# A change to a kernel

A Trainium2 kernel in Tile for eight cores. Each change is traced through the code before it is run; then its result is given, and at the end why.

## The inputs

From the reference program:

~~~python
D_MODEL = 2048
BATCH = 1
SEQ = 512
DEPTH = 1
MEM_LEN = 256
NORM_EPS = 1e-6
DA_HEADS = 8
DA_QK_DIM = 64
DA_V_DIM = 2 * DA_QK_DIM
DA_WIDTH = DA_HEADS * DA_V_DIM
Q_BLOCK = 128
HG_HEADS = 8
HG_DK = 128
HG_DV = 128
HG_WIDTH = HG_HEADS * HG_DV
HG_CHUNK = 64
MIX_WIDTH = DA_WIDTH + HG_WIDTH
DA_Q_COLS = DA_HEADS * 2 * DA_QK_DIM
DA_K_COLS = DA_HEADS * 2 * DA_QK_DIM
DA_V_COLS = DA_WIDTH
HG_KEY_COLS = HG_HEADS * HG_DK
HG_VAL_COLS = HG_HEADS * HG_DV
IN_SIZES = (DA_Q_COLS, DA_K_COLS, DA_V_COLS, HG_KEY_COLS, HG_KEY_COLS, HG_VAL_COLS, HG_VAL_COLS)
IN_COLS = sum(IN_SIZES)
IN_SPLITS = tuple(int(v) for v in np.cumsum(IN_SIZES)[:-1])
REL_BUCKETS = 32
REL_MAX_DIST = 128
CX_HEADS = 4
CX_HEAD_DIM = 128
CX_WIDTH = CX_HEADS * CX_HEAD_DIM
FFN_HIDDEN = ((8 * D_MODEL // 3 + 255) // 256) * 256
kernel_name = "hymba_style_diffattn_hgrn2_hybrid"
~~~

The reference program's inputs, by name, type and shape, before any split over the cores:

~~~text
x: bfloat16 [1, 512, 2048]
mem: bfloat16 [1, 256, 2048]
w_in: bfloat16 [1, 2048, 7168]
w_out: bfloat16 [1, 2048, 2048]
w_cq: bfloat16 [1, 2048, 512]
w_ckv: bfloat16 [1, 2048, 1024]
w_co: bfloat16 [1, 512, 2048]
w_ffn_in: bfloat16 [1, 2048, 11264]
w_ffn_out: bfloat16 [1, 5632, 2048]
mix_pre_g: bfloat16 [1, 2048]
mix_post_g: bfloat16 [1, 2048]
cross_pre_g: bfloat16 [1, 2048]
cross_post_g: bfloat16 [1, 2048]
mem_norm_g: bfloat16 [1, 2048]
ffn_pre_g: bfloat16 [1, 2048]
ffn_post_g: bfloat16 [1, 2048]
da_subln_g: bfloat16 [1, 128]
hg_onorm_g: bfloat16 [1, 128]
lambda_q1: bfloat16 [1, 64]
lambda_k1: bfloat16 [1, 64]
lambda_q2: bfloat16 [1, 64]
lambda_k2: bfloat16 [1, 64]
hg_lb_logits: bfloat16 [1, 1024]
rel_bias: bfloat16 [32, 8]
~~~

## The kernel

This version passes the check below.

~~~python
import numpy as np
import ml_dtypes
from concourse import mybir
import concourse.bass as bass
BF = mybir.dt.bfloat16
F32 = mybir.dt.float32
H16 = mybir.dt.float16
I16 = mybir.dt.int16
A = mybir.AluOpType
F = mybir.ActivationFunctionType
AX = mybir.AxisListType
G8 = [list(range(8))]
ALL = ("core_a", "core_b", "hbm")
NEG = -1.0e30
EPS = 1e-6
SLOT = {3: 0, 4: 1, 0: 2, 1: 3, 2: 4, 5: 5, 6: 6}
BANKS = {"pa": 4, "pm": 2, "pf": 2}
LEVELS = (64, 32, 16, 8, 4, 2, 1)
def input_shard_spec():
    return {
        "w_ckv": (None, None, ALL),
        "w_ffn_out": (None, ALL, None),
    }
def _bucket(d):
    if d < 16:
        return d
    v = 16 + int(np.float32(np.log(np.float32(d) / np.float32(16))) / np.float32(np.log(128 / 16)) * np.float32(16))
    return min(v, 31)
def _consts():
    p = np.arange(128)
    ident = np.eye(128, dtype=np.float32)
    anti = ident[::-1].copy()
    sel = np.zeros((2, 128, 32), np.float32)
    for tl in range(2):
        for q in range(128):
            sel[tl, q, 16 * tl + q % 16] = 1.0
    bfc = np.concatenate([ident, anti, sel[0], sel[1]], axis=1).astype(ml_dtypes.bfloat16)
    hfc = np.concatenate([ident, sel[0], sel[1]], axis=1).astype(np.float16)
    msum = (p[:, None] % 32 == p[None, :] % 32).astype(np.float32) / 2048.0
    msum2 = (p[:, None] % 64 == p[None, :] % 64).astype(np.float32) / 2048.0
    msum16 = (p[:, None] % 16 == p[None, :] % 16).astype(np.float32) / 2048.0
    f32c = np.concatenate([msum2, msum, msum16], axis=1)
    blob = np.concatenate([hfc.view(np.int16), bfc.view(np.int16), f32c.view(np.int16)], axis=1)
    onehot = np.zeros((33, 640), np.float32)
    for y in range(640):
        d = 511 - y
        if d >= 0:
            onehot[_bucket(d), y] = 8.0
        else:
            onehot[32, y] = 1.0
    onehot = onehot.astype(ml_dtypes.bfloat16)
    masks = np.zeros((128, 8, 128), np.int16)
    s = p[:, None]
    t = p[None, :]
    for li, b in enumerate(LEVELS):
        same = (s // (2 * b)) == (t // (2 * b))
        masks[:, li, :] = same & ((s // b) % 2 == 0) & ((t // b) % 2 == 1)
    masks[:, 7, :] = s == t
    return blob, onehot, masks
def kernel(tc, ins, outs):
    nc = tc.nc
    x = ins["x"][0]
    mem = ins["mem"][0]
    w_in = ins["w_in"][0]
    w_out = ins["w_out"][0]
    w_cq = ins["w_cq"][0]
    w_ckv = ins["w_ckv"][0]
    w_co = ins["w_co"][0]
    w_fi = ins["w_ffn_in"][0]
    w_fo = ins["w_ffn_out"][0]
    out = outs[0][0]
    blob, onehot, masks = _consts()
    d_blob = nc.inline_tensor(blob, name="c_blob")
    d_oh = nc.inline_tensor(onehot, name="c_oh")
    d_mask = nc.inline_tensor(masks, name="c_mask")
    d_v = nc.dram_tensor("bias_v", [8, 640], BF)
    d_x2 = nc.dram_tensor("x2_rows", [128, 512], F32)
    pid = nc.sync.partition_id()
    pidg = nc.gpsimd.partition_id()
    with (
        tc.sbuf_pool(name="cst", bufs=1) as cst,
        tc.sbuf_pool(name="wts", bufs=1) as wts,
        tc.sbuf_pool(name="ra", bufs=1) as ra,
        tc.sbuf_pool(name="rb", bufs=1) as rbp,
        tc.sbuf_pool(name="rx", bufs=1) as rx,
        tc.sbuf_pool(name="rw", bufs=1) as rw,
        tc.sbuf_pool(name="rh", bufs=1) as rh,
        tc.sbuf_pool(name="ry", bufs=1) as ry,
        tc.sbuf_pool(name="rz", bufs=1) as rz,
        tc.sbuf_pool(name="act", bufs=1) as act,
        tc.sbuf_pool(name="rot", bufs=2) as rot,
        tc.psum_pool(name="psum", bufs=1) as psp,
        tc.manual_schedule(engines={mybir.EngineType.SP}),
    ):
        def ps(shape, dt=F32, tag="pa"):
            return psp.tile(shape, dt, name=tag, tag=tag, bufs=BANKS[tag])
        nc.scalar.preload_act_table_set("natural_log_exp_and_others")
        epst = cst.tile([128, 1], F32, name="epst")
        nc.vector.memset(epst[:], EPS)
        qz = rh.tile([128, 7, 512], H16, name="qz", offset=0)
        kz = rh.tile([128, 7, 512], H16, name="kz", offset=7168)
        at_in = act.tile([128, 4, 128], H16, name="at_in")
        nc.vector.memset(qz[:], 0.0)
        nc.vector.memset(kz[:], 0.0)
        nc.vector.memset(at_in[:], 0.0)
        xo = rw.tile([128, 1024], BF, name="xo", offset=0)
        xsrc = x[bass.ds(pid * 64, 64), :]
        nc.sync.dma_start(out=xo[:], in_=bass.AP(xsrc.tensor, xsrc.offset, [[1024, 2], [2048, 64], [1, 1024]]))
        mo = rw.tile([128, 512], BF, name="mo", offset=2048)
        msrc = mem[bass.ds(pid * 32, 32), :]
        gmix = cst.tile([16, 128], BF, name="gmix")
        nc.scalar.dma_start(out=gmix[:], in_=ins["mix_pre_g"][0].rearrange("(k p) -> k p", p=128))
        cb = cst.tile([128, 1280], I16, name="cb")
        nc.scalar.dma_start(out=cb[:], in_=d_blob[:])
        chf = cb[:, 0:192].bitcast(H16)
        cbf = cb[:, 192:512].bitcast(BF)
        cf = cb[:, 512:1280].bitcast(F32)
        msum2, msum, msum16 = cf[:, 0:128], cf[:, 128:256], cf[:, 256:384]
        gm4 = cst.tile([4, 512], BF, name="gm4")
        nc.gpsimd.dma_start(out=gm4[:], in_=ins["mem_norm_g"][0].rearrange("(c n) -> c n", c=4))
        g48 = cst.tile([32, 128], BF, name="g48")
        for n, nm in enumerate(("cross_pre_g", "ffn_pre_g")):
            nc.gpsimd.dma_start(out=g48[16 * n : 16 * n + 16, :], in_=ins[nm][0].rearrange("(k p) -> k p", p=128))
        oh = cst.tile([33, 640], BF, name="oh")
        nc.gpsimd.dma_start(out=oh[:], in_=d_oh[:])
        rb = cst.tile([33, 8], BF, name="rb")
        nc.vector.memset(rb[32:33, :], NEG)
        nc.gpsimd.dma_start(out=rb[0:32, :], in_=ins["rel_bias"][:, :])
        lamv = cst.tile([128, 4, 64], BF, name="lamv")
        for n, nm in enumerate(("lambda_q1", "lambda_k1", "lambda_q2", "lambda_k2")):
            nc.gpsimd.dma_start(out=lamv[:, n, :], in_=ins[nm][0:1, :].broadcast_to([128, 64]))
        gv = cst.tile([128, 2, 128], BF, name="gv")
        nc.gpsimd.dma_start(out=gv[:, 0, :], in_=ins["da_subln_g"][0:1, :].broadcast_to([128, 128]))
        nc.gpsimd.dma_start(out=gv[:, 1, :], in_=ins["hg_onorm_g"][0:1, :].broadcast_to([128, 128]))
        ident = cbf[:, 0:128]
        anti = cbf[:, 128:256]
        sel = (cbf[:, 256:288], cbf[:, 288:320])
        ident16 = chf[:, 0:128]
        sel16 = (chf[:, 128:160], chf[:, 160:192])
        win = ra.tile([128, 16, 7, 128], BF, name="win", offset=0)
        wv = w_in.rearrange("(k p) (g c) -> p k g c", p=128, g=7)
        last_win = []
        def sync_dep(inst, on, cls="Sync"):
            tc.add_manual_dep(inst.ins, on.ins.name, mybir.DependencyInfo(getattr(mybir.DependencyClass, cls), mybir.DependencyReason.DATA), reason="order")
        chain = []
        def paced(inst, depth):
            if len(chain) >= depth:
                sync_dep(inst, chain[-depth])
            chain.append(inst)
        def load_win(gs):
            for k in range(0, 16, 4):
                for g in gs:
                    last_win[:] = last_win + [nc.sync.dma_start(out=win[:, k : k + 4, SLOT[g], :], in_=wv[:, k : k + 4, g, bass.ds(pid * 128, 128)])]
        load_win((3, 4))
        nc.sync.dma_start(out=mo[:], in_=bass.AP(msrc.tensor, msrc.offset, [[512, 4], [2048, 32], [1, 512]]))
        def sigmoid(dst, src):
            nc.scalar.activation(dst, src, F.Abs)
            nc.scalar.activation(dst, dst, F.Exp, scale=-1.0)
            nc.scalar.activation(dst, dst, F.Ln, bias=1.0)
            nc.vector.scalar_tensor_tensor(dst, src, 0.0, dst, A.min, A.subtract)
            nc.scalar.activation(dst, dst, F.Exp)
        def rsqrt_cols(dst, src, n, mul=1.0):
            nc.scalar.activation(dst, src, F.Ln, bias=epst[:], scale=mul)
            nc.scalar.activation(dst, dst, F.Exp, scale=-0.5)
        xst = cst.tile([128, 2], F32, name="xst")
        xjk = rw.tile([128, 1024], BF, name="xjk", offset=4096)
        nc.scalar.activation(xjk[:, 0:512], xo[:, 0:512], F.Square, accum_out=xst[:, 0:1])
        nc.vector.scalar_tensor_tensor(xjk[:, 512:1024], xo[:, 512:1024], 1.0, xo[:, 512:1024], A.mult, A.mult, accum_out=xst[:, 1:2])
        rps = ps([128, 1])
        for j in range(2):
            nc.tensor.matmul(rps[:], lhsT=msum2, rhs=xst[:, j : j + 1], start=j == 0, stop=j == 1)
        rx_ = cst.tile([128, 1], F32, name="rx_")
        rsqrt_cols(rx_[:], rps[:], 1)
        gT = cst.tile([128, 4, 16], F32, name="gT")
        gm_ps = ps([128, 16], BF)
        nc.tensor.transpose(gm_ps[:], gmix[:], ident[0:16, 0:16])
        nc.vector.tensor_copy(gT[:, 0, :], gm_ps[:])
        xh = xo[:].bitcast(H16)
        xsend = rw.tile([128, 8, 2, 64], H16, name="xsend", offset=6144)
        xT = [rbp.tile([128, 8, 512], H16, name=f"xT{q}", offset=8192 * q) for q in range(2)]
        for q in range(2):
            nc.vector.tensor_scalar(xh[:, 512 * q : 512 * q + 512], xo[:, 512 * q : 512 * q + 512], rx_[:], None, A.mult)
        for q in range(2):
            tp = ps([128, 4, 2, 64], H16)
            for kk in range(4):
                nc.tensor.transpose(tp[:, kk].rearrange("p c t -> p (c t)"), xh[:, 512 * q + 128 * kk : 512 * q + 128 * kk + 128], ident16)
            gap = gT[:, 0, :].rearrange("p (c k) -> p k c", c=2)[:, 4 * q : 4 * q + 4].unsqueeze(3).broadcast_to([128, 4, 2, 64])
            xready = nc.vector.tensor_mul(xsend[:, 4 * q : 4 * q + 4], tp[:], gap)
        with tc.collective(replica_groups=G8, stream="x", shared_outs=[xT[0][:], xT[1][:]], sems=2) as cc:
            incs = []
            for q in range(2):
                src = xsend[:, 4 * q : 4 * q + 4].rearrange("p k c t -> p (k c t)")
                incs.append(cc.remote_dma_broadcast_einops(xT[q][:], src, remote_sem=cc.sems[q], repeat="R p f -> S p R f"))
            for q in range(2):
                cc.wait_inc(cc.sems[q], incs[q], acquire=[xT[q][:]])
        gT_ps = ps([128, 48], BF)
        gm4v = gm4[:].rearrange("c (p k) -> c k p", k=4)
        for k in range(4):
            nc.tensor.transpose(gT_ps[:, 4 * k : 4 * k + 4], gm4v[:, k], ident[0:4, 0:4])
        nc.tensor.transpose(gT_ps[:, 16:48], g48[:], ident[0:32, 0:32])
        nc.vector.tensor_copy(gT[:, 1, :].rearrange("p (c k) -> p k c", c=4), gT_ps[:, 0:16].rearrange("p (k c) -> p k c", k=4))
        nc.vector.tensor_copy(gT[:, 2:4, :], gT_ps[:, 16:48].rearrange("p (a k) -> p a k", a=2))
        def xk(n):
            q, kk, c = n // 8, (n // 2) % 4, n % 2
            return 8 * c + 4 * q + kk, xT[q][:].rearrange("p R (k c t) -> p k c R t", k=4, c=2)[:, kk, c]
        load_win((0, 1))
        sync_dep(last_win[8], xready)
        vps = ps([8, 512])
        vps2 = ps([8, 128])
        nc.tensor.matmul(vps[:], lhsT=rb[:], rhs=oh[:, 0:512], start=True, stop=True)
        nc.tensor.matmul(vps2[:], lhsT=rb[:], rhs=oh[:, 512:640], start=True, stop=True)
        vsb = cst.tile([8, 640], BF, name="vsb")
        nc.vector.tensor_copy(vsb[:, 0:512], vps[:])
        nc.vector.tensor_copy(vsb[:, 512:640], vps2[:])
        nc.gpsimd.dma_start(out=d_v[:, :], in_=vsb[:])
        tr = cst.tile([128, 512], BF, name="tr")
        row = d_v[bass.ds(pidg, 1), 0:512]
        win_ap = bass.AP(row.tensor, row.offset, [[1, 128], [1, 512]])
        nc.gpsimd.dma_start(out=tr[:], in_=win_ap)
        load_win((2, 5, 6))
        mst = cst.tile([128, 1], F32, name="mst")
        nc.scalar.activation(xjk[:, 0:512], mo[:], F.Square, accum_out=mst[:])
        mps = ps([128, 1])
        nc.tensor.matmul(mps[:], lhsT=msum, rhs=mst[:], start=True, stop=True)
        rm_ = cst.tile([128, 1], F32, name="rm_")
        rsqrt_cols(rm_[:], mps[:], 1)
        mh = mo[:].bitcast(H16)
        nc.vector.tensor_scalar(mh, mo[:], rm_[:], None, A.mult)
        msend = rw.tile([128, 512], H16, name="msend", offset=8192)
        memT = rx.tile([128, 8, 512], H16, name="memT", offset=0)
        tp = ps([128, 4, 4, 32], H16, tag="pm")
        mhv = mh.rearrange("r (p k) -> r k p", k=4)
        for kk in range(4):
            nc.tensor.transpose(tp[:, kk].rearrange("p c t -> p (c t)"), mhv[:, kk], ident16)
        gap = gT[:, 1, :].rearrange("p (c k) -> p k c", c=4).unsqueeze(3).broadcast_to([128, 4, 4, 32])
        nc.vector.tensor_mul(msend[:].rearrange("p (k c t) -> p k c t", k=4, c=4), tp[:], gap)
        with tc.collective(replica_groups=G8, stream="m", shared_outs=[memT[:]], sems=1) as cc:
            inc = cc.remote_dma_broadcast_einops(memT[:], msend[:], remote_sem=cc.sems[0], repeat="R p f -> S p R f")
            mem_trigger = cc.last_trigger
            cc.wait_inc(cc.sems[0], inc, acquire=[memT[:]])
        mask = cst.tile([128, 8, 128], I16, name="mask")
        nc.sync.dma_start(out=mask[:], in_=d_mask[:])
        wckv = wts.tile([128, 16, 128], BF, name="wckv", offset=0)
        nc.sync.dma_start(out=wckv[:].rearrange("p (c k) n -> p c (k n)", c=4), in_=w_ckv.rearrange("(c p k) n -> p c (k n)", c=4, k=4))
        wo = rw.tile([128, 2, 2048], BF, name="wo", offset=16384)
        for b in range(2):
            nc.sync.dma_start(out=wo[:, b, :], in_=w_out[bass.ds(pid * 128 + 1024 * b, 128), :])
        wcq = rw.tile([128, 16, 512], BF, name="wcq", offset=0)
        for k in range(0, 16, 4):
            paced(nc.sync.dma_start(out=wcq[:, k : k + 4, :], in_=w_cq.rearrange("(k p) c -> p k c", p=128)[:, k : k + 4, :]), 3)
        xres = []
        for h in range(2):
            t = act.tile([128, 512], BF, name=f"xres{h}")
            row = x[bass.ds(pid * 16 + 256 * h, 1), :]
            for c in range(4):
                src = bass.AP(row.tensor, row.offset + 512 * c, [[128 * 2048, 2], [2048, 16], [1, 512]])
                nc.sync.dma_start(out=t[32 * c : 32 * c + 32, :], in_=src)
            xres.append(t)
        gpost = {}
        for nm in ("mix_post_g", "cross_post_g", "ffn_post_g"):
            t = cst.tile([128, 512], BF, name=nm)
            g = ins[nm][0:1, :]
            nc.sync.dma_start(out=t[:], in_=bass.AP(g.tensor, g.offset, [[512, 4], [0, 32], [1, 512]]))
            gpost[nm] = t
        qk_mm = {}
        def proj_T(g, R0=0, R1=8):
            p = ps([128, 8, 64], tag="pf")
            for n in range(16):
                k, xv = xk(n)
                mm = nc.tensor.matmul(p[:, R0:R1], lhsT=win[:, k, SLOT[g], :], rhs=xv[:, R0:R1], start=n == 0, stop=n == 15)
            qk_mm[R0 // 4] = mm
            return p[:, R0:R1].rearrange("p R t -> p (R t)")
        pf = proj_T(3)
        az = rh.tile([128, 512], F32, name="az", offset=16384)
        nc.scalar.activation(az[:], pf, F.Abs)
        nc.scalar.activation(az[:], az[:], F.Exp, scale=-1.0)
        nc.scalar.activation(az[:], az[:], F.Ln, bias=1.0)
        lf = rh.tile([128, 512], F32, name="lf", offset=18432)
        lf_op = nc.vector.scalar_tensor_tensor(lf[:], pf, 0.0, az[:], A.min, A.subtract)
        bc = rh.tile([128, 512], F32, name="bc", offset=20480)
        nc.vector.tensor_tensor_scan(bc[:], lf[:], lf[:], 0.0, A.add, A.bypass)
        nc.scalar.activation(az[:], lf[:], F.Exp)
        kh = rh.tile([128, 512], H16, name="kh", offset=22528)
        nc.vector.tensor_scalar(kh[:], az[:], -1.0, 1.0, A.mult, A.add)
        pq = proj_T(4)
        qh = rh.tile([128, 512], H16, name="qh", offset=23552)
        nc.scalar.activation(qh[:], pq, F.Copy)
        lsc = cst.tile([128, 2, 64], F32, name="lsc")
        lsum = cst.tile([128, 2], F32, name="lsum")
        for m in range(2):
            lam_op = nc.vector.scalar_tensor_tensor(lsc[:, m, :], lamv[:, 2 * m, :], 1.0, lamv[:, 2 * m + 1, :], A.mult, A.mult, accum_out=lsum[:, m : m + 1])
            sync_dep(lam_op, lf_op, "NoSync")
        lexp = cst.tile([128, 2], F32, name="lexp")
        nc.scalar.activation(lexp[:], lsum[:], F.Exp)
        nlam = cst.tile([128, 1], F32, name="nlam")
        nc.vector.tensor_sub(nlam[:], lexp[:, 1:2], lexp[:, 0:1])
        nc.vector.tensor_scalar(nlam[:], nlam[:], -0.2, None, A.add)
        gda = cst.tile([128, 128], F32, name="gda")
        lam_op = nc.vector.tensor_scalar(gda[:], gv[:, 0, :], 0.8, None, A.mult)
        ghg = cst.tile([128, 128], F32, name="ghg")
        sync_dep(lam_op, lf_op, "NoSync")
        lam_op = nc.vector.tensor_copy(ghg[:], gv[:, 1, :])
        sync_dep(lam_op, lf_op, "NoSync")
        qd = rh.tile([128, 512], H16, name="qd", offset=24576)
        kd = rh.tile([128, 512], H16, name="kd", offset=25600)
        def qk_half(h):
            for g, dst in ((0, qd), (1, kd)):
                p = proj_T(g, 4 * h, 4 * h + 4)
                nc.scalar.activation(dst[:, 256 * h : 256 * h + 256], p, F.Copy)
        vig = act.tile([128, 4, 384], H16, name="vig")
        sg = act.tile([128, 4, 128], F32, name="sg")
        def proj_tok(i):
            p = ps([128, 384], tag="pf")
            for n in range(16):
                k, xv = xk(n)
                for a in range(2):
                    nc.tensor.matmul(p[64 * a : 64 * a + 64, :], lhsT=xv[:, 2 * i + a], rhs=win[:, k, 4:7, :], start=n == 0, stop=n == 15, skip_group_check=True)
            nc.scalar.activation(vig[:, i, :], p[:], F.Copy)
        pool_ops = []
        def level_ops(b, lo, n, qdst, kdst):
            v = bc[:, lo : lo + 2 * b * n].rearrange("p (n b) -> p n b", b=2 * b)
            if b == 256:
                dd = rh.tile([128, 512], F32, name="ddx", offset=16384)
                ee = rh.tile([128, 512], F32, name="eex", offset=18432)
            else:
                dd = rot.tile([128, 256], F32, name="dd", bufs=2)
                ee = rot.tile([128, 256], F32, name="ee", bufs=2)
            dv = dd[:, 0 : 2 * b * n].rearrange("p (n b) -> p n b", b=2 * b)
            pool_ops.append(nc.gpsimd.tensor_sub(dv, v, v[:, :, b - 1 : b].broadcast_to([128, n, 2 * b])))
            ev = ee[:, 0 : 2 * b * n].rearrange("p (n b) -> p n b", b=2 * b)
            nc.scalar.activation(ev[:, :, 0:b], dv[:, :, 0:b], F.Exp, scale=-1.0)
            nc.scalar.activation(ev[:, :, b : 2 * b], dv[:, :, b : 2 * b], F.Exp)
            qv = qh[:, lo : lo + 2 * b * n].rearrange("p (n b) -> p n b", b=2 * b)
            kv = kh[:, lo : lo + 2 * b * n].rearrange("p (n b) -> p n b", b=2 * b)
            nc.vector.tensor_mul(kdst, kv[:, :, 0:b], ev[:, :, 0:b])
            nc.vector.tensor_mul(qdst, qv[:, :, b : 2 * b], ev[:, :, b : 2 * b])
        kx = act.tile([128, 3, 256], H16, name="kx")
        qx = act.tile([128, 3, 256], H16, name="qx")
        at_x = act.tile([128, 2, 128], H16, name="at_x")
        at_y = act.tile([128, 2, 256], H16, name="at_y")
        def hg_half(h):
            lo = 256 * h
            kd1 = kx[:, h, 0:128].unsqueeze(1)
            qd1 = qx[:, h, 0:128].unsqueeze(1)
            level_ops(128, lo, 1, qd1, kd1)
            for li, b in enumerate(LEVELS):
                n = 128 // b
                qv = qz[:, li, lo : lo + 256].rearrange("p (n b) -> p n b", b=2 * b)
                kv = kz[:, li, lo : lo + 256].rearrange("p (n b) -> p n b", b=2 * b)
                level_ops(b, lo, n, qv[:, :, b : 2 * b], kv[:, :, 0:b])
            px = ps([128, 128])
            nc.tensor.matmul(px[:], lhsT=kx[:, h, 0:128], rhs=qx[:, h, 0:128], start=True, stop=True)
            nc.scalar.activation(at_x[:, h, :], px[:], F.Copy)
            for l2 in range(4):
                pl = ps([128, 2, 2, 128])
                for e in range(2):
                    li = 2 * l2 + e
                    for tl in range(2):
                        t0 = lo + 128 * tl
                        if li < 7:
                            ka, qa = kz[:, li, t0 : t0 + 128], qz[:, li, t0 : t0 + 128]
                        else:
                            ka, qa = kh[:, t0 : t0 + 128], qh[:, t0 : t0 + 128]
                        nc.tensor.matmul(pl[:, e, tl, :], lhsT=ka, rhs=qa, start=True, stop=True, skip_group_check=True)
                for e in range(2):
                    li = 2 * l2 + e
                    nc.vector.copy_predicated(at_in[:, 2 * h : 2 * h + 2, :], mask[:, li, :].unsqueeze(1).broadcast_to([128, 2, 128]), pl[:, e])
        def hg_cross():
            level_ops(256, 0, 1, qx[:, 2, :].unsqueeze(1), kx[:, 2, :].unsqueeze(1))
            py = ps([128, 2, 256])
            for j in range(2):
                nc.tensor.matmul(py[:, j, :], lhsT=kx[:, 2, 128 * j : 128 * j + 128], rhs=qx[:, 2, :], start=True, stop=True, skip_group_check=True)
            nc.scalar.activation(at_y[:], py[:], F.Copy)
        om = [act.tile([128, 256], H16, name=f"om{i}") for i in range(4)]
        ysend = [ry.tile([128, 2048], H16, name=f"ysend{i}", offset=4096 * (i % 2)) for i in range(4)]
        yrecv = [rz.tile([128, 2048], H16, name=f"yrecv{i}", offset=4096 * (i % 2)) for i in range(4)]
        def hg_out(i):
            p = ps([128, 128])
            parts = [(at_in[:, i, :], i)]
            if i % 2 == 1:
                parts.append((at_x[:, i // 2, :], i - 1))
            if i >= 2:
                parts += [(at_y[:, j, 128 * (i - 2) : 128 * (i - 2) + 128], j) for j in range(2)]
            for n, (a, j) in enumerate(parts):
                nc.tensor.matmul(p[:], lhsT=a, rhs=vig[:, j, 128:256], start=n == 0, stop=n == len(parts) - 1)
            th = rot.tile([128, 128], F32, name="th")
            sigmoid(th[:], vig[:, i, 256:384])
            nc.gpsimd.tensor_mul(th[:], th[:], vig[:, i, 256:384])
            nc.gpsimd.tensor_mul(sg[:, i, :], th[:], ghg[:])
            s = rot.tile([128, 1], F32, name="hs")
            junk = rot.tile([128, 128], BF, name="junk")
            nc.scalar.activation(junk[:], p[:], F.Square, accum_out=s[:])
            rsqrt_cols(s[:], s[:], 1, 1.0 / 128)
            nc.vector.scalar_tensor_tensor(om[i][:, 128:256], p[:], s[:], sg[:, i, :], A.mult, A.mult)
        pms = {}
        def da_s(i):
            nk = 128 * (i + 1)
            u0 = 384 - 128 * i
            pm = []
            cs = rot.tile([128, 2], F32, name="cs")
            for m in range(2):
                p = ps([128, 512])
                q = slice(64 * m, 64 * m + 64)
                mm = nc.tensor.matmul(p[:, 0:nk], lhsT=anti, rhs=tr[:, u0:512], start=True, stop=False)
                sync_dep(mm, qk_mm[i // 2], "NoSync")
                nc.tensor.matmul(p[:, 0:nk], lhsT=qd[q, 128 * i : 128 * i + 128], rhs=kd[q, 0:nk], start=False, stop=True)
                mx = rot.tile([128, 1], F32, name="mx", bufs=4)
                nc.vector.reduce_max(mx[:], p[:, 0:nk], AX.X)
                nc.vector.tensor_scalar(mx[:], mx[:], -0.125, None, A.mult)
                e = rot.tile([128, 512], H16, name="pe", bufs=4)
                nc.scalar.activation(e[:, 0:nk], p[:, 0:nk], F.Exp, bias=mx[:], scale=0.125, accum_out=cs[:, m : m + 1])
                pm.append(e)
            nc.vector.reciprocal(cs[:], cs[:])
            nc.vector.tensor_mul(cs[:, 1:2], cs[:, 1:2], nlam[:])
            nc.vector.tensor_scalar(pm[1][:, 0:nk], pm[1][:, 0:nk], cs[:, 1:2], None, A.mult)
            nc.vector.scalar_tensor_tensor(pm[0][:, 0:nk], pm[0][:, 0:nk], cs[:, 0:1], pm[1][:, 0:nk], A.mult, A.add)
            pms[i] = pm
        def da_v(i):
            pm = pms[i]
            tp = ps([128, 4, 128], H16)
            for j in range(i + 1):
                nc.tensor.transpose(tp[:, j, :], pm[0][:, 128 * j : 128 * j + 128], ident16)
            aT = rot.tile([128, 4, 128], H16, name="aT")
            nc.vector.tensor_copy(aT[:, 0 : i + 1, :], tp[:, 0 : i + 1, :])
            po = ps([128, 128])
            for j in range(i + 1):
                nc.tensor.matmul(po[:], lhsT=aT[:, j, :], rhs=vig[:, j, 0:128], start=j == 0, stop=j == i)
            s = rot.tile([128, 1], F32, name="ds")
            junk = rot.tile([128, 128], BF, name="junk")
            nc.scalar.activation(junk[:], po[:], F.Square, accum_out=s[:])
            rsqrt_cols(s[:], s[:], 1, 1.0 / 128)
            nc.vector.scalar_tensor_tensor(om[i][:, 0:128], po[:], s[:], gda[:], A.mult, A.mult)
        def evac(n, dst, src):
            if n % 2 == 0:
                nc.vector.tensor_copy(dst, src)
            else:
                nc.scalar.activation(dst, src, F.Copy)
        def send_rows(dst, src, i):
            with tc.collective(replica_groups=G8, stream=("y", i), shared_outs=[dst[:]], sems=1) as cc:
                inc = cc.remote_dma_broadcast_einops(dst[:], src[:], remote_sem=cc.sems[0], rearrange="R (S r) f -> S (R r) f", sizes={"S": 8, "R": 8})
                cc.wait_inc(cc.sems[0], inc, acquire=[dst[:]])
        def out_proj(i):
            tp = ps([128, 2, 128], H16)
            for b in range(2):
                nc.tensor.transpose(tp[:, b, :], om[i][:, 128 * b : 128 * b + 128], ident16)
            oT = rot.tile([128, 2, 128], H16, name="oT")
            nc.vector.tensor_copy(oT[:], tp[:])
            for n in range(4):
                p = ps([128, 512])
                for b in range(2):
                    nc.tensor.matmul(p[:], lhsT=oT[:, b, :], rhs=wo[:, b, 512 * n : 512 * n + 512], start=b == 0, stop=b == 1)
                evac(n, ysend[i][:, 512 * n : 512 * n + 512], p[:])
            send_rows(yrecv[i], ysend[i], i)
        kvall = act.tile([128, 8, 256], H16, name="kvall")
        vmem = act.tile([128, 2, 512], H16, name="vmem")
        def mem_kv():
            mv = memT[:].rearrange("p R (k c t) -> p k c R t", k=4, c=4)
            p = ps([128, 8, 32], tag="pm")
            for k in range(16):
                nc.tensor.matmul(p[:], lhsT=wckv[:, k, :], rhs=mv[:, k % 4, k // 4], start=k == 0, stop=k == 15)
            kvs = act.tile([128, 256], H16, name="kvs")
            nc.scalar.activation(kvs[:], p[:].rearrange("p R t -> p (R t)"), F.Copy)
            with tc.collective(replica_groups=G8, stream="kv", shared_outs=[kvall[:]], sems=1) as cc:
                inc = cc.remote_dma_broadcast_einops(kvall[:], kvs[:], remote_sem=cc.sems[0], repeat="R p f -> S p R f")
                cc.wait_inc(cc.sems[0], inc, acquire=[kvall[:]])
            tp = ps([128, 2, 4, 128], H16, tag="pm")
            for mb in range(2):
                for hd in range(4):
                    nc.tensor.transpose(tp[:, mb, hd, :], kvall[:, 4 + hd, 128 * mb : 128 * mb + 128], ident16)
            nc.vector.tensor_copy(vmem[:], tp[:].rearrange("p m h d -> p m (h d)"))
        def row_rstd(src, nm, ms=None):
            s = rot.tile([128, 1], F32, name=nm + "s")
            junk = rot.tile([128, 512], BF, name="junk5", bufs=1)
            nc.scalar.activation(junk[:, 0 : src.shape[-1]], src, F.Square, accum_out=s[:])
            p = ps([128, 1], tag="pm")
            nc.tensor.matmul(p[:], lhsT=msum if ms is None else ms, rhs=s[:], start=True, stop=True)
            r = rot.tile([128, 1], F32, name=nm + "r")
            rsqrt_cols(r[:], p[:], 1)
            return r
        def reduce_rows(rec, sl, after=None):
            p = ps([128, 512], tag="pm")
            for c in range(4):
                for tl in range(2):
                    mm = nc.tensor.matmul(p[32 * c : 32 * c + 32, :], lhsT=sl[tl], rhs=rec[tl][:, 512 * c : 512 * c + 512], start=tl == 0, stop=tl == 1, skip_group_check=True)
                    if after is not None:
                        sync_dep(mm, after, "NoSync")
            return p
        def diag(r, nm):
            d = rot.tile([128, 128], H16, name="diag", bufs=2)
            nc.vector.tensor_scalar(d[:], ident16, r, None, A.mult)
            return d
        def gained(p, gain, dt=F32, nm="yn"):
            y = rot.tile([128, 512], dt, name=nm, bufs=1)
            nc.vector.tensor_mul(y[:], p[:], gain[:])
            return y
        hsend = [act.tile([128, 512], H16, name=f"hsend{h}") for h in range(2)]
        hall = [[rh.tile([128, 8, 256], H16, name=f"hall{h}{q}", offset=8192 * h + 4096 * q) for q in range(2)] for h in range(2)]
        x2s = []
        def middle(h):
            p = reduce_rows(yrecv[2 * h : 2 * h + 2], sel16, ffn_mm.get((0, 0)))
            r0 = row_rstd(p[:], f"x1_{h}")
            y = gained(p, gpost["mix_post_g"], H16, "y16")
            d0 = diag(r0[:], "d0")
            tp = ps([128, 4, 4, 32], tag="pm")
            for kk in range(4):
                dst = tp[:, kk].rearrange("p c t -> p (c t)")
                nc.tensor.matmul(dst, lhsT=xres[h][:, 128 * kk : 128 * kk + 128], rhs=ident, start=True, stop=False, skip_group_check=True)
                nc.tensor.matmul(dst, lhsT=y[:, 128 * kk : 128 * kk + 128], rhs=d0[:], start=False, stop=True, skip_group_check=True)
            h1T = rot.tile([128, 4, 4, 32], H16, name="h1T", bufs=1)
            gap = gT[:, 2, :].rearrange("p (c k) -> p k c", c=4).unsqueeze(3).broadcast_to([128, 4, 4, 32])
            nc.vector.tensor_mul(h1T[:], tp[:], gap)
            x1 = act.tile([128, 512], F32, name=f"x1_{h}")
            nc.vector.scalar_tensor_tensor(x1[:], y[:], r0[:], xres[h][:], A.mult, A.add)
            r1 = row_rstd(x1[:], f"c{h}")
            pq = ps([128, 128], tag="pm")
            for hd in range(4):
                for k in range(16):
                    nc.tensor.matmul(pq[:, 32 * hd : 32 * hd + 32], lhsT=wcq[:, k, 128 * hd : 128 * hd + 128], rhs=h1T[:, k % 4, k // 4, :], start=k == 0, stop=k == 15, skip_group_check=True)
            qx_ = rot.tile([128, 128], H16, name="qxs", bufs=1)
            nc.vector.tensor_copy(qx_[:], pq[:])
            psc = ps([128, 256], tag="pm")
            for hd in range(4):
                nc.tensor.matmul(psc[32 * hd : 32 * hd + 32, :], lhsT=qx_[:, 32 * hd : 32 * hd + 32], rhs=kvall[:, hd, :], start=True, stop=True, skip_group_check=True)
            mx = rot.tile([128, 1], F32, name="cmx")
            nc.vector.reduce_max(mx[:], psc[:], AX.X)
            rs = rot.tile([128, 1], F32, name="crs")
            nc.vector.tensor_scalar(rs[:], r1[:], 128.0 ** -0.5, None, A.mult)
            nc.vector.scalar_tensor_tensor(mx[:], mx[:], -1.0, rs[:], A.mult, A.mult)
            pe = rot.tile([128, 256], H16, name="cpe", bufs=1)
            ss = rot.tile([128, 1], F32, name="css")
            nc.scalar.activation(pe[:], psc[:], F.Exp, bias=mx[:], scale=rs[:], accum_out=ss[:])
            nc.vector.reciprocal(ss[:], ss[:])
            nc.vector.tensor_scalar(pe[:], pe[:], ss[:], None, A.mult)
            tp = ps([128, 2, 128], H16, tag="pm")
            for mb in range(2):
                nc.tensor.transpose(tp[:, mb, :], pe[:, 128 * mb : 128 * mb + 128], ident16)
            pT = rot.tile([128, 2, 128], H16, name="cpT", bufs=1)
            nc.vector.tensor_copy(pT[:], tp[:])
            po = ps([128, 128], tag="pm")
            for hd in range(4):
                for mb in range(2):
                    nc.tensor.matmul(po[:, 32 * hd : 32 * hd + 32], lhsT=vmem[:, mb, 128 * hd : 128 * hd + 128], rhs=pT[:, mb, 32 * hd : 32 * hd + 32], start=mb == 0, stop=mb == 1, skip_group_check=True)
            ox = rot.tile([128, 128], H16, name="cox", bufs=1)
            nc.vector.tensor_copy(ox[:], po[:])
            py = ps([128, 512], tag="pm")
            for hd in range(4):
                for c in range(4):
                    nc.tensor.matmul(py[32 * c : 32 * c + 32, :], lhsT=ox[:, 32 * hd : 32 * hd + 32], rhs=wco[:, hd, 512 * c : 512 * c + 512], start=hd == 0, stop=hd == 3, skip_group_check=True)
            ry_ = row_rstd(py[:], f"x2_{h}")
            y = gained(py, gpost["cross_post_g"])
            x2h = rot.tile([128, 512], H16, name="x2h", bufs=1)
            nc.vector.scalar_tensor_tensor(x2h[:], y[:], ry_[:], x1[:], A.mult, A.add)
            r2 = row_rstd(x2h[:], f"f{h}")
            x2 = rh.tile([128, 512], F32, name=f"x2_{h}", offset=16384 + 2048 * h)
            nc.vector.scalar_tensor_tensor(x2[:], y[:], ry_[:], x1[:], A.mult, A.add)
            x2s.append(x2)
            d2 = diag(r2[:], "d2")
            with tc.collective(replica_groups=G8, stream=("h", h), shared_outs=[hall[h][0][:], hall[h][1][:]], sems=2) as cc:
                incs = []
                for q in range(2):
                    tp = ps([128, 2, 4, 32], tag="pm")
                    for kk in range(2):
                        c0 = 128 * (2 * q + kk)
                        nc.tensor.matmul(tp[:, kk].rearrange("p c t -> p (c t)"), lhsT=x2h[:, c0 : c0 + 128], rhs=d2[:], start=True, stop=True, skip_group_check=True)
                    gap = gT[:, 3, :].rearrange("p (c k) -> p k c", c=4)[:, 2 * q : 2 * q + 2].unsqueeze(3).broadcast_to([128, 2, 4, 32])
                    piece = hsend[h][:, 256 * q : 256 * q + 256]
                    nc.vector.tensor_mul(piece.rearrange("p (k c t) -> p k c t", k=2, c=4), tp[:], gap)
                    incs.append(cc.remote_dma_broadcast_einops(hall[h][q][:], piece, remote_sem=cc.sems[q], repeat="R p f -> S p R f"))
                for q in range(2):
                    cc.wait_inc(cc.sems[q], incs[q], acquire=[hall[h][q][:]])
        hid = [(ra, wts)[h].tile([128, 6, 256], BF, name=f"hid{h}", offset=(24576, 0)[h]) for h in range(2)]
        zsend = [ry.tile([128, 2048], BF, name=f"zsend{i}", offset=4096 * (i % 2)) for i in range(4)]
        zrecv = [rz.tile([128, 2048], BF, name=f"zrecv{i}", offset=4096 * (i % 2)) for i in range(4)]
        ffn_mm = {}
        def ffn_in(h, js):
            hv = [hall[h][q][:].rearrange("p R (k c T r) -> p k c T R r", k=2, c=4, T=2) for q in range(2)]
            for j in js:
                p = ps([128, 2, 256], tag="pa")
                m = 128 if j < 5 else 64
                for u in range(2 if j < 5 else 1):
                    for n in range(16):
                        kk, c = n // 4, n % 4
                        mm = nc.tensor.matmul(p[:, u, :], lhsT=wfi[u][:, 4 * c + kk, 128 * j : 128 * j + 128], rhs=hv[kk // 2][:, kk % 2, c], start=n == 0, stop=n == 15, skip_group_check=True)
                ffn_mm[h, j] = mm
                gate = p[0:m, 0, :]
                up = p[:, 1, :] if j < 5 else p[64:128, 0, :]
                th = rot.tile([128, 256], F32, name="fth", bufs=2)
                sigmoid(th[0:m, :], gate)
                nc.vector.tensor_mul(th[0:m, :], th[0:m, :], gate)
                nc.vector.tensor_mul(hid[h][0:m, j, :], th[0:m, :], up)
        def ffn_out(h, T):
            i = 2 * h + T
            for n in range(4):
                p = ps([128, 512], tag="pa")
                for j in range(6):
                    m = 128 if j < 5 else 64
                    nc.tensor.matmul(p[:], lhsT=hid[h][0:m, j, 128 * T : 128 * T + 128], rhs=wfo[0:m, j, 512 * n : 512 * n + 512], start=j == 0, stop=j == 5)
                evac(n, zsend[i][:, 512 * n : 512 * n + 512], p[:])
            send_rows(zrecv[i], zsend[i], i)
        fin = [rh.tile([128, 8, 512], BF, name=f"fin{h}", offset=8192 * h) for h in range(1)]
        def finish(h):
            p = reduce_rows(zrecv[2 * h : 2 * h + 2], sel)
            r = row_rstd(p[:], f"z{h}")
            y = gained(p, gpost["ffn_post_g"])
            o = act.tile([128, 512], BF, name=f"x3_{h}")
            nc.vector.scalar_tensor_tensor(o[:], y[:], r[:], x2s[h][:], A.mult, A.add)
            with tc.collective(replica_groups=G8, stream=("f", h), shared_outs=[fin[h][:]], sems=1) as cc:
                inc = cc.remote_dma_broadcast_einops(fin[h][:], o[:], remote_sem=cc.sems[0], repeat="R p f -> S p R f")
                cc.wait_inc(cc.sems[0], inc, acquire=[fin[h][:]])
            for c in range(4):
                for tl in range(2):
                    r0 = 256 * h + 128 * tl
                    dst = out[r0 : r0 + 128, 512 * c : 512 * c + 512].rearrange("(R r) f -> r R f", r=16)
                    eng = nc.sync if (c + tl) % 2 == 0 else nc.scalar
                    eng.dma_start(out=dst, in_=fin[h][32 * c + 16 * tl : 32 * c + 16 * tl + 16, :, :])
        gp8 = cst.tile([128, 256], BF, name="gp8")
        g = ins["ffn_post_g"][0:1, :]
        nc.gpsimd.dma_start(out=gp8[:], in_=bass.AP(g.tensor, g.offset, [[256, 8], [0, 16], [1, 256]]))
        x2p = []
        finT = [rh.tile([128, 8, 256], BF, name=f"finT{T}", offset=8192 + 4096 * T) for T in range(2)]
        def x2_eighths():
            nc.gpsimd.dma_start(out=d_x2[:, :], in_=x2s[1][:])
            for T in range(2):
                x2p.append(rx.tile([128, 256], F32, name=f"x2p{T}", offset=1024 * T))
                for c in range(4):
                    src = bass.AP(d_x2, (32 * c + 16 * T) * 512, [[256, 2], [512, 16], [1, 256]])
                    nc.gpsimd.dma_start(out=x2p[T][32 * c : 32 * c + 32, :], in_=src)
        def finish_tile(T):
            p = ps([128, 256], tag="pm")
            for c in range(4):
                for a in range(2):
                    c0 = 256 * (2 * c + a)
                    nc.tensor.matmul(p[32 * c : 32 * c + 32, :], lhsT=sel[a], rhs=zrecv[2 + T][:, c0 : c0 + 256], start=a == 0, stop=a == 1, skip_group_check=True)
            r = row_rstd(p[:], f"zt{T}", msum16)
            y = rot.tile([128, 256], F32, name="yt", bufs=1)
            nc.vector.tensor_mul(y[:], p[:], gp8[:])
            o = rx.tile([128, 256], BF, name=f"x3t{T}", offset=2048 + 512 * T)
            nc.vector.scalar_tensor_tensor(o[:], y[:], r[:], x2p[T][:], A.mult, A.add)
            with tc.collective(replica_groups=G8, stream=("t", T), shared_outs=[finT[T][:]], sems=1) as cc:
                inc = cc.remote_dma_broadcast_einops(finT[T][:], o[:], remote_sem=cc.sems[0], repeat="R p f -> S p R f")
                cc.wait_inc(cc.sems[0], inc, acquire=[finT[T][:]])
            for c in range(8):
                r0 = 256 + 128 * T
                dst = out[r0 : r0 + 128, 256 * c : 256 * c + 256].rearrange("(R r) f -> r R f", r=16)
                eng = nc.sync if c % 2 == 0 else nc.scalar
                eng.dma_start(out=dst, in_=finT[T][16 * c : 16 * c + 16, :, :])
        def _w(f, n):
            def g(*a):
                with nc.named_scope(n + '_'.join(str(q)[:2] for q in a)):
                    return f(*a)
            return g
        qk_half = _w(qk_half, 'qk_half')
        da_s = _w(da_s, 'da_s')
        da_v = _w(da_v, 'da_v')
        proj_tok = _w(proj_tok, 'proj_tok')
        hg_half = _w(hg_half, 'hg_half')
        hg_cross = _w(hg_cross, 'hg_cross')
        hg_out = _w(hg_out, 'hg_out')
        out_proj = _w(out_proj, 'out_proj')
        mem_kv = _w(mem_kv, 'mem_kv')
        x2_eighths = _w(x2_eighths, 'x2_eighths')
        middle = _w(middle, 'middle')
        finish_tile = _w(finish_tile, 'finish_tile')
        ffn_in = _w(ffn_in, 'ffn_in')
        ffn_out = _w(ffn_out, 'ffn_out')
        finish = _w(finish, 'finish')
        qk_half(0)
        da_s(0)
        da_s(1)
        proj_tok(0)
        proj_tok(1)
        hg_half(0)
        sync_dep(mem_trigger, pool_ops[7], "NoSync")
        da_v(0)
        da_v(1)
        hg_out(0)
        hg_out(1)
        out_proj(0)
        out_proj(1)
        qk_half(1)
        mem_kv()
        wco = rx.tile([128, 4, 2048], BF, name="wco", offset=0)
        for k in range(4):
            paced(nc.sync.dma_start(out=wco[:, k, :], in_=w_co[128 * k : 128 * k + 128, :]), 3)
        proj_tok(2)
        proj_tok(3)
        wfg = ra.tile([128, 16, 768], BF, name="wfg", offset=0)
        wfu = rbp.tile([128, 16, 704], BF, name="wfu", offset=0)
        wfi = (wfg, wfu)
        hg_half(1)
        hg_cross()
        middle(0)
        da_s(2)
        da_s(3)
        da_v(2)
        da_v(3)
        hg_out(2)
        hg_out(3)
        out_proj(2)
        out_proj(3)
        fv = w_fi.rearrange("(k p) c -> p k c", p=128)
        for c0, cn, kn in ((0, 256, 8), (256, 448, 4)):
            for u in range(2):
                for k in range(0, 16, kn):
                    src = fv[:, k : k + kn, bass.ds(pid * 704 + 5632 * u + c0, cn)]
                    paced(nc.sync.dma_start(out=wfi[u][:, k : k + kn, c0 : c0 + cn], in_=src), 3)
        nc.gpsimd.tensor_copy(wfg[:, :, 704:768], wfu[:, :, 640:704])
        ffn_in(0, (0,))
        middle(1)
        x2_eighths()
        wfo = rw.tile([128, 6, 2048], BF, name="wfo", offset=0)
        for j in range(5):
            paced(nc.sync.dma_start(out=wfo[:, j, :], in_=w_fo[128 * j : 128 * j + 128, :]), 3)
        nc.sync.dma_start(out=wfo[0:64, 5, :], in_=w_fo[640:704, :])
        ffn_in(0, range(1, 6))
        ffn_out(0, 0)
        ffn_out(0, 1)
        finish(0)
        ffn_in(1, range(6))
        ffn_out(1, 0)
        ffn_out(1, 1)
        finish_tile(0)
        finish_tile(1)
~~~

## The check

Each version is built for the chip and then run in the instruction-level simulator with its race detector on. The run must end, and the outputs must be finite and agree with the reference within bounds. A version can fail by a data race, a semaphore race, a deadlock, NaN or inf, wrong values, a read of memory that it has not written, or a refusal by the build. The simulator fills memory that was never written with NaN and refuses most reads of bytes that still belong to an earlier tile. Tile gives a tile its slot at its first write; tiles of one tag take their slots in the order in which the code first writes them, while other ready work may be reordered; a deadlock over slots is found when the kernel is built. The race detector takes semaphore waits and drains, with what follows from them, as order. Queue order serves between TensorE's matmuls and transposes, except in the row-tile case below; on another engine it does not order a compute instruction's write after an earlier compute instruction's read, whatever the distance. It also counts as data races, when nothing orders them, two engines on one PSUM bank and 32-partition quadrant, reads included; two matmuls from different row tiles of one tiling mode into one bank and quadrant; and two Pool instructions in which different Q7 cores both read or both write the same 16 partitions, the cores being counted from each operand's start partition. A wait on an engine's compute instruction covers its earlier compute instructions. Most reads of SBUF or PSUM bytes last written under another tensor's name are refused, padding included.

## Change 1, to the kernel above

~~~diff
--- before.py
+++ after.py
@@ -435,9 +435,11 @@
                 nc.vector.tensor_copy(dst, src)
             else:
                 nc.scalar.activation(dst, src, F.Copy)
+        triggers = []
         def send_rows(dst, src, i):
             with tc.collective(replica_groups=G8, stream=("y", i), shared_outs=[dst[:]], sems=1) as cc:
                 inc = cc.remote_dma_broadcast_einops(dst[:], src[:], remote_sem=cc.sems[0], rearrange="R (S r) f -> S (R r) f", sizes={"S": 8, "R": 8})
+                triggers.append(cc.last_trigger)
                 cc.wait_inc(cc.sems[0], inc, acquire=[dst[:]])
         def out_proj(i):
             tp = ps([128, 2, 128], H16)
@@ -555,6 +557,7 @@
             nc.vector.scalar_tensor_tensor(x2[:], y[:], ry_[:], x1[:], A.mult, A.add)
             x2s.append(x2)
             d2 = diag(r2[:], "d2")
+            yield
             with tc.collective(replica_groups=G8, stream=("h", h), shared_outs=[hall[h][0][:], hall[h][1][:]], sems=2) as cc:
                 incs = []
                 for q in range(2):
@@ -668,8 +671,8 @@
         da_s(0)
         da_s(1)
         proj_tok(0)
+        hg_half(0)
         proj_tok(1)
-        hg_half(0)
         sync_dep(mem_trigger, pool_ops[7], "NoSync")
         da_v(0)
         da_v(1)
@@ -681,15 +684,21 @@
         mem_kv()
         wco = rx.tile([128, 4, 2048], BF, name="wco", offset=0)
         for k in range(4):
-            paced(nc.sync.dma_start(out=wco[:, k, :], in_=w_co[128 * k : 128 * k + 128, :]), 3)
+            ld = nc.sync.dma_start(out=wco[:, k, :], in_=w_co[128 * k : 128 * k + 128, :])
+            if k == 0:
+                sync_dep(ld, triggers[1])
+            paced(ld, 3)
         proj_tok(2)
+        hg_cross()
+        mid0 = middle(0)
+        next(mid0)
         proj_tok(3)
         wfg = ra.tile([128, 16, 768], BF, name="wfg", offset=0)
         wfu = rbp.tile([128, 16, 704], BF, name="wfu", offset=0)
         wfi = (wfg, wfu)
         hg_half(1)
-        hg_cross()
-        middle(0)
+        for _ in mid0:
+            pass
         da_s(2)
         da_s(3)
         da_v(2)
@@ -706,7 +715,8 @@
                     paced(nc.sync.dma_start(out=wfi[u][:, k : k + kn, c0 : c0 + cn], in_=src), 3)
         nc.gpsimd.tensor_copy(wfg[:, :, 704:768], wfu[:, :, 640:704])
         ffn_in(0, (0,))
-        middle(1)
+        for _ in middle(1):
+            pass
         x2_eighths()
         wfo = rw.tile([128, 6, 2048], BF, name="wfo", offset=0)
         for j in range(5):
~~~

### Trace

1. The hunks in order.
 - `triggers = []`, and `triggers.append(cc.last_trigger)` inside `send_rows`: a Python list; no memory touched.
 - `yield` in `middle` before the `("h", h)` collective: `middle` becomes a generator; `d2`, `x2h`, `hsend`, `hall` stay on the far side.
 - `hg_half(0)` moves ahead of `proj_tok(1)`: tags `pa`, `pf`, `dd`, `ee`.
 - The first `wco` load gains `sync_dep(ld, triggers[1])`: an SP wait on a trigger.
 - `hg_cross()` moves ahead of `hg_half(1)`: `ddx`, `eex`, `kx`/`qx` slice 2, `at_y`, one `pa` bank.
 - `middle(0)` up to the yield moves ahead of `proj_tok(3)`; its rest follows `hg_half(1)`.
 - `middle(1)` is driven by a `for`.

2. Is every part of the generator executed? `_w` returns `f(*a)`, so calling `middle(0)` yields a generator and emits nothing; only the profile scope is lost. `next(mid0)` emits everything through `d2 = diag(...)`. `for _ in mid0: pass` emits the collective and ends. `for _ in middle(1)` stops once at the yield and continues to the end. `x2s` receives x2_0, then x2_1, so `x2s[0]` in `finish(0)` and `x2s[1]` in `x2_eighths` are right. The free names `wco` and `ffn_mm` are bound before `next(mid0)`; `ffn_mm.get((0, 0))` is None there, as before. All code is emitted once.

3. Does the split break the reuse of `rh`? Offsets are bytes: `qz` takes 7·512·2 = 7168 from 0, `kz` runs 7168 to 14336. `hall00` is 0 to 4096 and `hall01` 4096 to 8192, so both lie over `qz`/`kz`. `hg_half(1)` still writes and reads `qz`, `kz` after the first half of `middle(0)`. The only writer of `hall` is the broadcast under `shared_outs=[hall[h][0][:], hall[h][1][:]]`, which stands after the yield, and the resume stands after `hg_half(1)`. The destination release therefore still follows those matmuls on each core. The yield's placement settles this one.

4. The other `rh` write in the early part is `x2_0`, bytes 16384 to 18432. Earlier tenants are `az` and `ddx`; `eex` and `lf` sit at 18432, where `x2_1` comes. If `hg_cross` were still behind `middle(0)`, `ddx` would destroy `x2_0` before `finish(0)`. The new text calls `hg_cross()` just before `mid0 = middle(0)`, so the tenants are `az`, `ddx`, `x2_0`, and `lf`, `eex`, `x2_1`. `az` is last read by the `kh` op and `lf` by the scan and the `Exp`, all long before. `bc` at 20480, `kh` at 22528 and `qh` at 23552, which `hg_half(1)` still needs, are beyond 18432 and untouched.

5. Are the inputs of the early `hg_cross` written? `level_ops(256, 0, 1, ...)` reads `bc`, `qh`, `kh` over all 512 columns; these come from `proj_T(3)` and `proj_T(4)` at the start. It writes slice 2 of `kx`/`qx`; `hg_half(1)` writes slice 1. `py` is 2·256·4 = 2048 bytes, one bank. `at_y` has `act` storage of its own and is read in `hg_out(2)` and `hg_out(3)`. `pool_ops[8]` is now the cross subtraction, but the only index used is 7. `hg_half(0)` makes 1 + 7 = 8 calls, indices 0 to 7, so `pool_ops[7]` is the same operation as before.

6. Rotating tags. The early part uses `pm`, `diag`, `y16`, `h1T`, `junk5`, `yn`, `x2h`. Between yield and resume only `proj_tok(3)` (`pf`) and `hg_half(1)` (`pa`, `dd`, `ee`) are emitted, none of those tags. `d0` and `d2` fill the two `diag` slots; the next `diag` is in `middle(1)`, after all four readers of `d2`. `x2h`, with one slot, is held across the yield and next wanted in `middle(1)`. `pm` has two banks: `r2`'s sum is read by `rsqrt_cols` before the yield, so both banks free themselves without any later instruction. No slot cycle arises.

7. Does the SP wait close a cycle? SP keeps code order, so the `wco` load blocks everything behind it: `wfi`, `wfo` and output loads. `triggers` holds y0 at 0 and y1 at 1 by then, since `out_proj(0)` and `out_proj(1)` precede. Trigger 1 needs `ysend1`, thus `om[1]`, `wo`, `win`, `gda`, `ghg`; every load for these is issued earlier on SP or on other queues. The peers' readiness for `yrecv1`, its first use, needs nothing from later SP work. The load also waits for `memT`'s readers in `mem_kv`, because `wco` covers rx bytes 0 to 16384 and `memT` 0 to 8192; that too stands earlier. The wait points backward only.

8. Is a trigger usable as the producer? `mem_trigger` from the same attribute already goes through `sync_dep` as an object with `.ins`; here `.ins.name` is taken. How the builder counts a trigger's completion is not in the printed lines. The data safety of `wco` does not rest on this edge: the overlap with `memT` is tracked by its own accesses, and `paced` keeps the chain.

9. Does early `middle(0)` block a peer? It reads `yrecv0/1`, `kvall`, `vmem`, `wcq`, `wco`, `xres`, all with producers emitted before. A PE queue stalled at `reduce_rows` waits for sends from peers' `out_proj(0)` and `out_proj(1)`, which precede the same point there. `yrecv2` reuses offset 0 of `yrecv0`, but `out_proj(2)` still follows `middle(0)`'s reads. All cores emit the same sequence of collectives.

10. `hg_half(0)` before `proj_tok(1)`: it reads `bc`, `qh`, `kh`, `mask`, never `vig`; `da_v(1)` and `hg_out(1)` read `vig[:, 1]` after `proj_tok(1)`. `at_in` columns 0 and 1 are read before `hg_half(1)`, which writes 2 and 3. No producer moved behind its reader.

11. Weighing: no race, stale read or cycle was found. The riskiest new access is `x2_0` at byte 16384, written ahead of `hg_half(1)`; it is closed by `hg_cross()` preceding `mid0 = middle(0)`. Next is the `hall` broadcast over `qz`/`kz`, closed by the `yield`. The residual doubt is the Sync edge on a trigger. The forecast is a pass.

Verdict before the run: it passes the check (chance of passing: 85 in 100).

### Result

The version passed the check.

## Why change 1 passed

A near version deadlocked:

~~~text
concourse.bass_interp.DeadlockException: Deadlock detected!
Tile ddx_1199 (needed by I-1201, InstTensorTensor from kernel.py::329) is waiting for a slot of tag 'offset=16384 bytes=2048 bufs=1 align_bytes=32' of pool 'rh' (bufs=1); all of that tag's slots are held by x2_0_1054.
Tile wfo_1647 (needed by I-1648, InstDMACopy from kernel.py::718) is waiting for a slot of tag 'offset=0 bytes=24576 bufs=1 align_bytes=32' of pool 'rw' (bufs=1); live tiles on the bytes of that tag's free slots: wcq_284, wo_281.
[cut]
~~~

From that version to this one:

~~~diff
--- before.py
+++ after.py
@@ -558,4 +558,5 @@
             x2s.append(x2)
             d2 = diag(r2[:], "d2")
+            yield
             with tc.collective(replica_groups=G8, stream=("h", h), shared_outs=[hall[h][0][:], hall[h][1][:]], sems=2) as cc:
                 incs = []
@@ -689,5 +690,7 @@
             paced(ld, 3)
         proj_tok(2)
-        middle(0)
+        hg_cross()
+        mid0 = middle(0)
+        next(mid0)
         proj_tok(3)
         wfg = ra.tile([128, 16, 768], BF, name="wfg", offset=0)
@@ -695,5 +698,6 @@
         wfi = (wfg, wfu)
         hg_half(1)
-        hg_cross()
+        for _ in mid0:
+            pass
         da_s(2)
         da_s(3)
@@ -712,5 +716,6 @@
         nc.gpsimd.tensor_copy(wfg[:, :, 704:768], wfu[:, :, 640:704])
         ffn_in(0, (0,))
-        middle(1)
+        for _ in middle(1):
+            pass
         x2_eighths()
         wfo = rw.tile([128, 6, 2048], BF, name="wfo", offset=0)
~~~

The weakest place is bytes 16384 to 18432 of `rh`, a single slot shared by `az`, `ddx` and `x2_0`. `x2_0` stays live until `finish(0)` reads `x2s[0]`. The line that keeps this right is `hg_cross()` standing directly before `mid0 = middle(0)`: `ddx` gets the slot first, and its readers lie inside `hg_cross`.

The near version had `middle(0)` first and `hg_cross()` after `hg_half(1)`. Its message names exactly this: `ddx_1199` waits for the slot held by `x2_0_1054`. From the code the circle closes: `finish(0)` needs `zrecv`, so `ffn_out(0, ...)`, so `wfo`. The message's second line has `wfo_1647` waiting for `wcq_284` and `wo_281`. `wo` is read by `out_proj(2)` and `out_proj(3)`, which need `om[2]` and `om[3]`, hence `at_y`, hence `ddx`. The deciding rule, from the message and the settled slot rule, is that a single slot passes on only after its holder's last use.

The `yield` keeps `hall` (bytes 0 to 8192) behind `hg_half(1)` in code order, which still uses `qz` and `kz` at 0 to 14336. The printed part of the message does not mention that overlap; its effect alone is not run. The original kernel was protected because `hg_cross()` preceded `middle(0)` there too.

On a chip. No chip run of this version is shown, and a pass in the simulator leaves that open.

The trace in hindsight. Step 4 decided it, naming the shared bytes and the line that orders the tenants; step 3 closed the `hall` overlap. Step 4 is false in one phrase: "`ddx` would destroy `x2_0` before `finish(0)`". Tile does not let `ddx` overwrite the live tile; it waits for the slot, and the near version deadlocked in the build. The trace did not follow the circle through `wfo`, `wo`, `out_proj(2)` and `at_y`. Step 1 is false in placing `d2` and `x2h` on the far side of the `yield`: both are written before it, as steps 2 and 6 say, and only their reads by the matmuls into `tp` come after. Step 5 is false in saying that `level_ops(256, 0, 1, ...)` reads `qh` and `kh` over all 512 columns: only `bc` is read whole, while the two `tensor_mul` calls read `kh` columns 0 to 255 and `qh` columns 256 to 511. What step 7 calls output loads are stores. None of these slips changes the verdict. The byte ranges, the `pool_ops` indices and the trigger index recount correctly. The result settles for the checker step 8's doubt, a guess about unseen builder lines: the edge on `triggers[1]` builds and runs.

To carry over. When a stage is moved earlier in a kernel with tiles at fixed offsets, list the tenants of each single slot it writes, and check that no earlier-needed tenant comes after a tile whose last reader depends on that tenant's result.
